# A change to a kernel

A Trainium2 kernel in Tile. Each change is traced through the code before it is run; then its result is given, and at the end why.

## The inputs

From the reference program:

~~~python
D_MODEL = 2048
BATCH = 1
SEQ = 512
DEPTH = 1
PLE_DIM = 256
SG_HEADS = 4
SG_HEAD_DIM = 128
SG_WIDTH = SG_HEADS * SG_HEAD_DIM
SG_CHUNK = 128
SC_GROUPS = 4
SC_GROUP_DIM = 128
SC_WIDTH = SC_GROUPS * SC_GROUP_DIM
SC_KERNEL = 3
GDN_HEADS = 8
GDN_HEAD_DIM = 128
GDN_WIDTH = GDN_HEADS * GDN_HEAD_DIM
GDN_CONV = 4
GDN_CHUNK = 64
MIX_WIDTH = SG_WIDTH + SC_WIDTH + GDN_WIDTH
D_FF = 4 * D_MODEL
EPS = 1e-6
IN_SIZES = (2 * SG_WIDTH, 3 * SC_WIDTH, 3 * GDN_WIDTH, GDN_WIDTH, GDN_HEADS, GDN_HEADS)
IN_COLS = int(sum(IN_SIZES))
IN_SPLITS = [int(s) for s in np.cumsum(IN_SIZES)[:-1]]
kernel_name = "hybrid_sgu_shortconv_gdn_block"
_first_inputs = setup_inputs
_narrow_inputs = setup_inputs
~~~

The reference program's inputs, by name, type and shape:

~~~text
x: float32 [1, 512, 2048]
p: float32 [1, 1, 512, 256]
norm_mix: float32 [1, 2048]
w_in: float32 [1, 2048, 6672]
sg_ln_g: float32 [1, 512]
sg_ln_b: float32 [1, 512]
sg_w: float32 [1, 4, 128, 128]
sg_b: float32 [1, 4, 128]
sc_conv: float32 [1, 3, 512]
gdn_conv: float32 [1, 4, 3072]
gdn_a_log: float32 [1, 8]
gdn_dt_bias: float32 [1, 8]
gdn_norm: float32 [1, 128]
out_norm_a: float32 [1, 512]
out_norm_b: float32 [1, 512]
w_o: float32 [1, 2048, 2048]
norm_ffn: float32 [1, 2048]
w_ff1: float32 [1, 2048, 8192]
w_ff2: float32 [1, 8192, 2048]
norm_ple: float32 [1, 2048]
w_ple_gate: float32 [1, 2048, 2048]
w_ple_proj: float32 [1, 256, 2048]
norm_final: float32 [2048]
~~~

## The kernel

This version passes the check below. Parts that the changes do not touch are left out, as marked.

~~~python
from contextlib import ExitStack
import numpy as np
import concourse.bass as bass
import concourse.tile as tile
from concourse import mybir
from concourse.masks import make_identity
from concourse._compat import with_exitstack
F32 = mybir.dt.float32
F32R = mybir.dt.float32r
U8 = mybir.dt.uint8
AF = mybir.ActivationFunctionType
ALU = mybir.AluOpType
AX = mybir.AxisListType
PSUM = bass.MemoryType.PSUM
P = 128
S = 512
NT = S // P
D = 2048
KD = D // P
DFF = 8192
H = 8
# ... lines 22 to 28 stand in the diff
    low = np.zeros((P, P), np.float32)
    for l in range(NLEV):
        b = 1 << l
        low[((i // (2 * b)) == (j // (2 * b))) & ((i & b) != 0) & ((j & b) == 0)] = l + 1
    return low
@with_exitstack
def hybrid_block(ctx: ExitStack, tc: tile.TileContext, x, p, norm_mix, w_in, sg_ln_g, sg_ln_b, sg_w,
                 sg_b, sc_conv, gdn_conv, gdn_a_log, gdn_dt_bias, gdn_norm, out_norm_a, out_norm_b,
                 w_o, norm_ffn, w_ff1, w_ff2, norm_ple, w_ple_gate, w_ple_proj, norm_final,
# ... lines 38 to 40 left out
    norm_mix, w_in, sg_ln_g, sg_ln_b, sg_w, sg_b = (a[0] for a in (norm_mix, w_in, sg_ln_g, sg_ln_b, sg_w, sg_b))
    sc_conv, gdn_conv = sc_conv[0], gdn_conv[0]
    w_o, w_ff1, w_ff2, w_ple_gate, w_ple_proj = (a[0] for a in (w_o, w_ff1, w_ff2, w_ple_gate, w_ple_proj))
    out = out[0]
    const = ctx.enter_context(tc.tile_pool(name="const", bufs=1))
    dram = ctx.enter_context(tc.tile_pool(name="dram", bufs=1, space=bass.MemoryType.DRAM))
    r1 = ctx.enter_context(tc.tile_pool(name="r1", bufs=1))
    r2 = ctx.enter_context(tc.tile_pool(name="r2", bufs=2))
    wst = ctx.enter_context(tc.tile_pool(name="wst", bufs=3))
    small = ctx.enter_context(tc.tile_pool(name="small", bufs=2))
    xt = [r2.tile([P, 2, D], F32, name="r2") for _ in range(2)]
    with tc.high_priority():
        for tt in range(NT):
            nc.sync.dma_start(xt[tt // 2][:, tt % 2], x[tt * P:(tt + 1) * P])
    ident = const.tile([P, P], F32, name="ident")
    make_identity(nc, ident)
    ones = const.tile([P, P], F32, name="ones")
    nc.vector.memset(ones, 1.0)
    triu = const.tile([P, P], F32, name="triu")
    strict = const.tile([P, P], F32, name="strict")
    nc.gpsimd.affine_select(triu, ones, pattern=[[1, P]], compare_op=ALU.is_ge, fill=0.0, base=0,
                            channel_multiplier=-1)
    nc.gpsimd.affine_select(strict, ones, pattern=[[-1, P]], compare_op=ALU.is_gt, fill=0.0, base=0,
                            channel_multiplier=1)
# ... lines 65 to 76 left out
    for nm, src in (("gcw", gdn_conv.rearrange("j (g q) -> (j g) q", q=P)),
                    ("scw", sc_conv.rearrange("j (g q) -> (j g) q", q=P)),
                    ("ona", out_norm_a.rearrange("o (g q) -> (o g) q", q=P)),
                    ("onb", out_norm_b.rearrange("o (g q) -> (o g) q", q=P)),
                    ("gno", gdn_norm), ("sgb", sg_b)):
# ... lines 82 to 90 left out
    def rstd(dst, ssq, n, count):
        ms = small.tile([P, n], F32, name="rs_ms")
        nc.vector.tensor_scalar(ms, ssq, 1.0 / count, EPS, ALU.mult, ALU.add)
        nc.gpsimd.tensor_tensor(dst, ms, mhalf[:, :n], ALU.pow)
    def bc(ap, n):
        return ap.unsqueeze(2).broadcast_to([ap.shape[0], ap.shape[1], n])
    def mid(ap, n):
        return ap.unsqueeze(1).broadcast_to([ap.shape[0], n, ap.shape[1]])
    def wload(shape, parts, dst=None):
        n = int(np.prod(shape))
        def view(t):
            t = t[:, :n]
            if len(shape) == 2:
                return t.rearrange("q (a b) -> q a b", a=shape[0])
            return t.rearrange("q (a b c) -> q a b c", a=shape[0], b=shape[1])
        raw = wst.tile([P, 1024], F32, name="wraw", bufs=2)
        if dst is None:
            dst = view(wst.tile([P, 1024], F32R, name="wh")), view(wst.tile([P, 1024], F32R, name="wl"))
        rv = view(raw)
        with tc.high_priority(offset=2000):
            for sel, src in parts:
                nc.sync.dma_start(sel(rv), src)
            nc.scalar.copy(dst[0], rv)
            nc.vector.tensor_tensor(dst[1], rv, dst[0].bitcast(F32), ALU.subtract)
        return dst
    def seg_parts(wdram, segs, k0, kc):
        parts = []
        o = 0
        for c0, c in segs:
            parts.append((lambda v, o=o, c=c: v[:, :, o:o + c],
# ... lines 121 to 126 stand in the diff
        nc.tensor.matmul(ps, al, bh, start=False, stop=stop)
    def split(dh, dl, src, scale=None):
        if scale is None:
            nc.scalar.copy(dh, src)
            nc.vector.tensor_tensor(dl, src, dh.bitcast(F32), ALU.subtract)
        else:
            nc.scalar.activation(dh, src, AF.Copy, scale=scale)
            nc.vector.scalar_tensor_tensor(dl, src, scale, dh.bitcast(F32), ALU.mult, ALU.subtract)
    def transpose_split(pool, tag, src, th, tl, kt, tt):
        ps = pool.tile([P, 4, P], F32, name=tag)
# ... lines 137 to 143 stand in the diff
    nc.tensor.transpose(ps[:, :nrows], rows[:nrows], ident[:nrows, :nrows])
    ccol = const.tile([P, P], F32, name="ccol")
    nc.vector.tensor_copy(ccol[:, :nrows], ps[:, :nrows])
    def cslice(nm):
        r0, n = cols[nm]
        return ccol[:, r0:r0 + n]
    ona, onb, gno, sgb = (cslice(nm) for nm in ("ona", "onb", "gno", "sgb"))
    scw = cslice("scw").rearrange("q (j g) -> q j g", j=3)
    gcw = cslice("gcw").rearrange("q (j g) -> q j g", j=4)
    XH = r1.tile([P, KD, S], F32R, name="XH")
# ... lines 154 to 168 stand in the diff
            for a in range(kc):
                k = k0 + a
                for b in range(nb):
                    ps = psums[b]
# ... lines 173 to 178 stand in the diff
                    for b, c in enumerate(cols)]
        return src
    def token_outer(wdram, segs, xh, xl, nk, kc, pool, tags, name, evac):
        n = sum(c for _, c in segs)
        rh = pool.tile([P, nk, n], F32R, name=tags[0])
        rl = pool.tile([P, nk, n], F32R, name=tags[1])
        for k0 in range(0, nk, kc):
            wload((kc, n), seg_parts(wdram, segs, k0, kc), dst=(rh[:, k0:k0 + kc], rl[:, k0:k0 + kc]))
        for tt in range(NT):
            ps = name()
# ... lines 189 to 196 stand in the diff
    uvg = uvp.tile([P, NT, 1024], F32, name="uvg")
    def gelu(tt, ps, o, n):
        nc.scalar.activation(uvg[:, tt, o:o + n], ps[:, :n], AF.Gelu_apprx_tanh)
    xctx = ExitStack()
    xp = xctx.enter_context(tc.tile_pool(name="xp", bufs=1))
    scr = xp.tile([P, 2, D], F32, name="scr")
    gm = scr[:, 0]
    with tc.high_priority():
        nc.scalar.dma_start(gm, norm_mix.unsqueeze(0).broadcast_to([P, D]))
    for tt in range(NT):
        xv = xt[tt // 2][:, tt % 2]
        ssq = small.tile([P, 1], F32, name="xssq")
        nc.scalar.activation(scr[:, 1], xv, AF.Square, accum_out=ssq)
        rs = small.tile([P, 1], F32, name="xrs")
        rstd(rs, ssq, 1, D)
        nc.vector.scalar_tensor_tensor(xv, xv, rs, gm, ALU.mult, ALU.mult)
        for k in range(0, KD, 4):
            transpose_split(pg, "g", xv[:, k * P:(k + 4) * P], XH, XL, k, tt)
    with tc.tile_pool(name="w0", bufs=1) as w0:
        def evac0(tt, ps):
            nc.vector.tensor_copy(ab[:, tt], ps[:, 292:308])
            gelu(tt, ps, 0, 292)
# ... lines 219 to 292 stand in the diff
        nc.scalar.activation(t2, bv, AF.Exp, scale=-1.0)
        nc.scalar.activation(nea, alog, AF.Exp)
        nc.vector.tensor_scalar(t2, t2, 1.0, None, ALU.add)
        nc.vector.reciprocal(beta, t2)
        nc.vector.tensor_scalar(t2, t1, 1.0, None, ALU.add)
        nc.scalar.activation(g, t2, AF.Ln)
        nc.vector.tensor_scalar(t2, t2, -1.0, None, ALU.add)
        nc.vector.tensor_scalar(m8, t2, 0.0, None, ALU.is_equal)
        nc.vector.tensor_scalar(t3, t2, 1e-30, None, ALU.max)
        nc.vector.reciprocal(t3, t3)
        nc.vector.tensor_tensor(g, g, t1, ALU.mult)
        nc.vector.tensor_tensor(g, g, t3, ALU.mult)
# ... lines 305 to 310 stand in the diff
        nc.tensor.matmul(ps[:, 1], strict, gf, start=True, stop=True)
# ... lines 312 to 347 stand in the diff
                nc.tensor.transpose(ps[:, n], src[:, n * P:(n + 1) * P], ident)
            return ps
        def back(src):
            return to_token(src.rearrange("q a b -> q (a b)"))
        def ssq_of(src, nm, junk=None):
            r = gd.tile([P, NT], F32, name=nm, bufs=2)
            for n in range(NT):
# ... lines 355 to 367 stand in the diff
            kps = to_token(f["k"])
            kt = gd.tile([P, NT, P], F32, name="kt", bufs=2)
            nc.scalar.copy(kt, kps)
            kss = ssq_of(kps, "kss")
            krs = gd.tile([P, NT], F32, name="krs", bufs=2)
            rstd(krs, kss, NT, 1.0)
            br = gd.tile([P, NT], F32, name="br", bufs=2)
# ... lines 375 to 384 stand in the diff
            AT = gd.tile([P, NT, P], F32, name="AT", bufs=2)
            nc.vector.scalar_tensor_tensor(AT, ps, -1.0, dec, ALU.mult, ALU.mult)
            nc.sync.dma_start(mats(atd[h]), AT)
# ... lines 388 to 402 stand in the diff
            rstd(qrs, qss, NT, 1.0)
            nc.vector.tensor_scalar(qrs, qrs, float(P) ** -0.5, None, ALU.mult)
            tb = gd.tile([nb, BASE, BASE], F32, name="tb")
            nc.gpsimd.tensor_copy(tb, eyeb)
            for j in range(BASE - 1):
                m = BASE - 1 - j
                pr = gd.tile([nb, BASE, BASE], F32, name="tbp", bufs=2)
                nc.vector.tensor_tensor(pr[:, :m, :j + 1], blk[:, j, j + 1:].unsqueeze(2).broadcast_to([nb, m, j + 1]),
# ... lines 411 to 421 stand in the diff
            nc.vector.tensor_tensor(etr, e3[:, 1, :, h], krs, ALU.mult)
            eg, el = e3[:, 0, :, h], e3[:, 2, :, h]
# ... lines 424 to 445 stand in the diff
                    w = gd.tile([P, P], F32, name="w")
# ... lines 447 to 452 stand in the diff
                nc.scalar.copy(vw, ps)
# ... lines 454 to 459 stand in the diff
                    if n:
                        nc.vector.scalar_tensor_tensor(st2, st, el[:, n:n + 1], ps, ALU.mult, ALU.add)
                    else:
                        nc.vector.tensor_copy(st2, ps)
                if n:
                    ps = pg.tile([P, P], F32, name="g")
                    nc.tensor.matmul(ps, qs, st, start=True, stop=True)
                    nc.scalar.activation(o[:, n], ps, AF.Copy, scale=eg[:, n:n + 1])
                ps = pg.tile([P, P], F32, name="g")
                nc.tensor.matmul(ps, inT[:, n], vw, start=True, stop=True)
                if n:
                    nc.vector.tensor_tensor(o[:, n], o[:, n], ps, ALU.add)
                else:
                    nc.vector.tensor_copy(o[:, n], ps)
                if n < NT - 1:
                    st = st2
            oss = ssq_of(o, "oss", junk=gd.tile([P, NT, P], F32, name="pr"))
            cc = gd.tile([P, NT], F32, name="cc", bufs=2)
            nc.vector.tensor_tensor(cc, qrs, qrs, ALU.mult)
            nc.vector.tensor_tensor(cc, cc, oss, ALU.mult)
            ors = gd.tile([P, NT], F32, name="ors", bufs=2)
# ... lines 481 to 533 stand in the diff
        return hc
    def grow(src, c):
# ... lines 536 to 547 stand in the diff
        r = res.tile([P, NT], F32, name=nm)
# ... lines 549 to 579 stand in the diff
                split(hidH[:, gq * 4 + b], hidL[:, gq * 4 + b], ps[b])
        last = ch == NCH - 1
        if last:
# ... lines 583 to 629 stand in the diff
_OUTS = [((1, 512, 2048), 'float32')]
def kernel(**inputs):
    import concourse.bacc as bacc
    from concourse.bass_utils import run_bass_kernel_spmd
    nc = bacc.Bacc("TRN2", target_bir_lowering=False, num_devices=1)
    arrays, args = {}, []
    named = [(n, np.ascontiguousarray(inputs[n])) for n in _INS] + [("lev_masks", block_levels())]
    for name, a in named:
        arrays[f"in_{name}_dram"] = a
        args.append(nc.dram_tensor(f"in_{name}_dram", a.shape, mybir.dt.from_np(a.dtype), kind="ExternalInput").ap())
    for i, (shape, dtype) in enumerate(_OUTS):
        args.append(nc.dram_tensor(f"out_{i}_dram", shape, mybir.dt.from_np(np.dtype(dtype)), kind="ExternalOutput").ap())
# ... lines 642 to 645 left out
~~~

## The check

Each version is built for the chip and then run in the instruction-level simulator with its race detector on. The run must end, and the outputs must be finite and agree with the reference within bounds. A version can fail by a data race, a semaphore race, a deadlock, NaN or inf, wrong values, a read of memory that it has not written, or a refusal by the build. The simulator fills memory that was never written with NaN and refuses most reads of bytes that still belong to an earlier tile. Tile gives a tile its slot at its first write; tiles of one tag take their slots in the order in which the code first writes them, while other ready work may be reordered; a deadlock over slots is found when the kernel is built.

## Change 1, to the kernel above

~~~diff
--- before.py
+++ after.py
@@ -22,7 +22,9 @@
 EPS = 1e-6
 SG0, SC0, QKV0, Z0, AB0 = 0, 1024, 2560, 5632, 6656
 NLEV = 7
+WAIT = 6
 BASE = 16
+PUMP = 2
 def block_levels():
     i = np.arange(P)[:, None]
     j = np.arange(P)[None, :]
@@ -121,6 +123,21 @@
                           wdram[k0 * P:(k0 + kc) * P, c0:c0 + c].rearrange("(a q) c -> q a c", q=P)))
             o += c
         return parts
+    bg = []
+    count = [0]
+    def pump():
+        for gen in list(bg):
+            try:
+                next(gen)
+            except StopIteration:
+                bg.remove(gen)
+    def drain():
+        while bg:
+            pump()
+    def tick():
+        count[0] += 1
+        if count[0] % PUMP == 0:
+            pump()
     def mm3(ps, ah, al, bh, bl, start, stop):
         nc.tensor.matmul(ps, ah, bh, start=start, stop=False)
         nc.tensor.matmul(ps, ah, bl, start=False, stop=False)
@@ -137,7 +154,7 @@
         for q in range(4):
             nc.tensor.transpose(ps[:, q], src[:, q * P:(q + 1) * P], ident)
         split(th[:, kt:kt + 4, tt * P:(tt + 1) * P], tl[:, kt:kt + 4, tt * P:(tt + 1) * P], ps)
-    pp = ExitStack()
+    pp = ctx
     pd = pp.enter_context(tc.tile_pool(name="pd", bufs=4, space=PSUM))
     pg = pp.enter_context(tc.tile_pool(name="pg", bufs=4, space=PSUM))
     ps = pg.tile([P, P], F32, name="g")
@@ -154,15 +171,18 @@
     XL = r1.tile([P, KD, S], F32R, name="XL")
     def mix(k):
         return mixH[k // 8][:, k % 8], mixL[k // 8][:, k % 8]
-    def token_major(wdram, segs, xh, xl, nk, psums, kc, sel=lambda k: k):
+    def token_major(wdram, segs, xh, xl, nk, psums, kc, order=None):
         n = sum(c for _, c in segs)
-        for k0 in range(0, nk, kc):
+        order = order or range(0, nk, kc)
+        for i, k0 in enumerate(order):
             wh, wl = wload((kc, n), seg_parts(wdram, segs, k0, kc))
             for a in range(kc):
                 k = k0 + a
                 for tt in range(NT):
                     ts = slice(tt * P, (tt + 1) * P)
-                    mm3(psums[tt][:, :n], xh(k)[:, ts], xl(k)[:, ts], wh[:, a], wl[:, a], k == 0, k == nk - 1)
+                    mm3(psums[tt][:, :n], xh(k)[:, ts], xl(k)[:, ts], wh[:, a], wl[:, a],
+                        i == 0 and a == 0, i == len(order) - 1 and a == kc - 1)
+                    tick()
     def feature_major(src, nb, nk, kc, psums):
         for k0 in range(0, nk, kc):
             wh, wl = wload((kc, nb, P), src(k0, kc))
@@ -173,6 +193,7 @@
                     nc.tensor.matmul(ps, wh[:, a, b], XH[:, k], start=k == 0, stop=False)
                     nc.tensor.matmul(ps, wl[:, a, b], XH[:, k], start=False, stop=False)
                     nc.tensor.matmul(ps, wh[:, a, b], XL[:, k], start=False, stop=k == nk - 1)
+                    tick()
     def col_blocks(w, cols):
         def src(k0, kc):
             return [(lambda v, b=b: v[:, :, b], w[k0 * P:(k0 + kc) * P, c:c + P].rearrange("(a q) c -> q a c", q=P))
@@ -189,8 +210,10 @@
             ts = slice(tt * P, (tt + 1) * P)
             for k in range(nk):
                 mm3(ps[:, :n], xh(k)[:, ts], xl(k)[:, ts], rh[:, k], rl[:, k], k == 0, k == nk - 1)
+                tick()
             evac(tt, ps)
-    gs = pp.enter_context(tc.tile_pool(name="gs", bufs=1))
+    gsp = tc.tile_pool(name="gs", bufs=1, side="right")
+    gs = gsp.__enter__()
     ab = gs.tile([P, NT, 16], F32, name="ab")
     sgctx = ExitStack()
     uvp = sgctx.enter_context(tc.tile_pool(name="uvp", bufs=1))
@@ -219,74 +242,30 @@
         token_outer(w_in, [(0, 292), (AB0, 16)], lambda k: XH[:, k], lambda k: XL[:, k], KD, 2, w0,
                     ("w0h", "w0l"), lambda: pd.tile([P, 512], F32, name="d"), evac0)
     xctx.close()
-    with tc.tile_pool(name="sg", bufs=1) as sg:
-        lng = sg.tile([P, 512], F32, name="lng")
-        nc.scalar.dma_start(lng, sg_ln_g.unsqueeze(0).broadcast_to([P, 512]))
-        lnb = sg.tile([P, 512], F32, name="lnb")
-        nc.scalar.dma_start(lnb, sg_ln_b.unsqueeze(0).broadcast_to([P, 512]))
-        sw = sg.tile([P, 4, P], F32, name="sw")
-        nc.scalar.dma_start(sw, sg_w.rearrange("h t s -> t h s"))
-        swps = pg.tile([P, 4, P], F32, name="g")
-        for h in range(4):
-            nc.tensor.transpose(swps[:, h], sw[:, h], ident)
-        swT = sg.tile([P, 4, P], F32, name="swT")
-        nc.vector.tensor_tensor(swT, swps, mid(triu, 4), ALU.mult)
-        mixH = [r2.tile([P, 8, S], F32R, name="r2")]
-        mixL = [r2.tile([P, 8, S], F32R, name="r2")]
-        for o in (292, 658):
-            ps = [pd.tile([P, 512], F32, name="d") for _ in range(NT)]
-            token_major(w_in, [(o, 366)], lambda k: XH[:, k], lambda k: XL[:, k], KD, ps, 2)
-            for tt in range(NT):
-                gelu(tt, ps[tt], o, 366)
-        vn = sg.tile([P, NT, 512], F32, name="vn")
-        for tt in range(NT):
-            v = uvg[:, tt, 512:].rearrange("q (h d) -> q h d", h=4)
-            mu = sg.tile([P, 4], F32, name="mu", bufs=2)
-            nc.vector.tensor_reduce(mu, v, AX.X, ALU.add)
-            nc.vector.tensor_scalar(mu, mu, 1.0 / P, None, ALU.mult)
-            vc = vn[:, tt].rearrange("q (h d) -> q h d", h=4)
-            nc.vector.tensor_tensor(vc, v, bc(mu, P), ALU.subtract)
-            sq = sg.tile([P, 4, P], F32, name="sgsq", bufs=2)
-            nc.scalar.activation(sq, vc, AF.Square)
-            var = sg.tile([P, 4], F32, name="var", bufs=2)
-            nc.vector.tensor_reduce(var, sq, AX.X, ALU.add)
-            rs = sg.tile([P, 4], F32, name="sgrs", bufs=2)
-            rstd(rs, var, 4, P)
-            nc.vector.tensor_tensor(vc, vc, bc(rs, P), ALU.mult)
-            nc.vector.tensor_tensor(vn[:, tt], vn[:, tt], lng, ALU.mult)
-            nc.vector.tensor_tensor(vn[:, tt], vn[:, tt], lnb, ALU.add)
-        for h in range(4):
-            hs = slice(h * P, (h + 1) * P)
-            ps = pg.tile([P, NT, P], F32, name="g")
-            nc.tensor.matmul(ps, swT[:, h], vn[:, :, hs], start=True, stop=True)
-            ya = sg.tile([P, NT, P], F32, name="ya", bufs=2)
-            nc.vector.scalar_tensor_tensor(ya, ps, sgb[:, h:h + 1], uvg[:, :, hs], ALU.add, ALU.mult)
-            sq = sg.tile([P, 4, P], F32, name="sgsq", bufs=2)
-            nc.scalar.activation(sq, ya, AF.Square)
-            var = sg.tile([P, 4], F32, name="var", bufs=2)
-            nc.vector.tensor_reduce(var, sq, AX.X, ALU.add)
-            rs = sg.tile([P, 4], F32, name="sgrs", bufs=2)
-            rstd(rs, var, 4, P)
-            nc.vector.tensor_tensor(ya, ya, bc(rs, P), ALU.mult)
-            ps = pg.tile([P, NT, P], F32, name="g")
-            for tt in range(NT):
-                nc.tensor.transpose(ps[:, tt], ya[:, tt], ident)
-            mh, ml = mix(h)
-            split(mh, ml, ps.rearrange("q a b -> q (a b)"), ona[:, h:h + 1])
-    sgctx.close()
-    mixd = [dram.tile([P, S], F32, name=f"mix{h}") for h in range(H)]
-    with tc.tile_pool(name="gd", bufs=1) as gd:
-        av, bv = ab[:, :, 0:8], ab[:, :, 8:16]
-        g = gs.tile([P, NT, H], F32, name="gg")
-        beta = gs.tile([P, NT, H], F32, name="beta")
-        e3 = gs.tile([P, 3, NT, H], F32, name="e3")
-        nbe = gs.tile([P, NT, H], F32, name="nbe")
-        sp = gs.tile([P, NT, H], F32, name="sp")
-        t1 = gs.tile([P, NT, H], F32, name="t1")
-        t2 = gs.tile([P, NT, H], F32, name="t2")
-        t3 = gs.tile([P, NT, H], F32, name="t3")
-        m8 = gs.tile([P, NT, H], U8, name="m8")
-        nea = gs.tile([P, H], F32, name="nea")
+    def mats(t):
+        return t.rearrange("(n j) i -> j n i", n=NT)[:P]
+    def diag(t):
+        v = t[:]
+        return bass.AP(tensor=v.tensor, offset=v.offset, ap=[[BASE * (P + 1), NT * P // BASE], [P, BASE], [1, BASE]])
+    av, bv = ab[:, :, 0:8], ab[:, :, 8:16]
+    g = gs.tile([P, NT, H], F32, name="gg")
+    beta = gs.tile([P, NT, H], F32, name="beta")
+    e3 = gs.tile([P, 3, NT, H], F32, name="e3")
+    nbe = gs.tile([P, NT, H], F32, name="nbe")
+    sp = gs.tile([P, NT, H], F32, name="sp")
+    t1 = gs.tile([P, NT, H], F32, name="t1")
+    t2 = gs.tile([P, NT, H], F32, name="t2")
+    t3 = gs.tile([P, NT, H], F32, name="t3")
+    m8 = gs.tile([P, NT, H], U8, name="m8")
+    nea = gs.tile([P, H], F32, name="nea")
+    decd = [dram.tile([P, NT * P], F32, name=f"dec{h}") for h in range(H)]
+    atd = [dram.tile([NT * (P + 1), P], F32, name=f"at{h}") for h in range(H)]
+    td = [dram.tile([NT * (P + 1), P], F32, name=f"td{h}") for h in range(H)]
+    eyeb = gs.tile([NT * P // BASE, BASE, BASE], F32, name="eyeb")
+    nc.vector.memset(eyeb, 0.0)
+    for i in range(BASE):
+        nc.vector.memset(eyeb[:, i, i:i + 1], 1.0)
+    def prep():
         nc.vector.tensor_tensor(sp, av, mid(dtb, NT), ALU.add)
         nc.scalar.activation(t1, sp, AF.Abs)
         nc.scalar.activation(t1, t1, AF.Exp, scale=-1.0)
@@ -305,6 +284,8 @@
         nc.vector.copy_predicated(g, m8, t1)
         nc.vector.scalar_tensor_tensor(g, sp, 0.0, g, ALU.max, ALU.add)
         nc.vector.scalar_tensor_tensor(g, g, -1.0, mid(nea, NT), ALU.mult, ALU.mult)
+        for _ in range(8):
+            yield
         ps = pg.tile([P, 3, NT * H], F32, name="g")
         gf = g.rearrange("q a b -> q (a b)")
         nc.tensor.matmul(ps[:, 0], triu, gf, start=True, stop=True)
@@ -312,36 +293,93 @@
         nc.tensor.matmul(ps[:, 2], ones, gf, start=True, stop=True)
         nc.scalar.activation(e3.rearrange("q a b c -> q a (b c)"), ps, AF.Exp)
         nc.vector.scalar_tensor_tensor(nbe, beta, -1.0, e3[:, 0], ALU.mult, ALU.mult)
+        zero = sg.tile([P, NT, P], F32, name="de", bufs=2)
+        nc.gpsimd.memset(zero, 0.0)
+        for h in range(H):
+            nc.sync.dma_start(mats(td[h]), zero)
+        for h in range(H):
+            gmask = sg.tile([P, NT, P], F32, name="gmk", bufs=2)
+            nc.gpsimd.tensor_tensor(gmask, mid(triu, NT), bc(g[:, :, h], P), ALU.mult)
+            yield
+            yield
+            ps = pg.tile([P, NT, P], F32, name="g")
+            nc.tensor.matmul(ps, strict, gmask, start=True, stop=True)
+            dec = sg.tile([P, NT, P], F32, name="de", bufs=2)
+            nc.scalar.activation(dec, ps, AF.Exp)
+            nc.gpsimd.tensor_tensor(dec, dec, mid(triu, NT), ALU.mult)
+            nc.sync.dma_start(decd[h], dec.rearrange("q a b -> q (a b)"))
+            yield
+    sg = sgctx.enter_context(tc.tile_pool(name="sg", bufs=1))
+    if True:
+        lng = sg.tile([P, 512], F32, name="lng")
+        nc.scalar.dma_start(lng, sg_ln_g.unsqueeze(0).broadcast_to([P, 512]))
+        lnb = sg.tile([P, 512], F32, name="lnb")
+        nc.scalar.dma_start(lnb, sg_ln_b.unsqueeze(0).broadcast_to([P, 512]))
+        sw = sg.tile([P, 4, P], F32, name="sw")
+        nc.scalar.dma_start(sw, sg_w.rearrange("h t s -> t h s"))
+        swps = pg.tile([P, 4, P], F32, name="g")
+        for h in range(4):
+            nc.tensor.transpose(swps[:, h], sw[:, h], ident)
+        swT = sg.tile([P, 4, P], F32, name="swT")
+        nc.vector.tensor_tensor(swT, swps, mid(triu, 4), ALU.mult)
+        mixH = [r2.tile([P, 8, S], F32R, name="r2")]
+        mixL = [r2.tile([P, 8, S], F32R, name="r2")]
+        bg.append(prep())
+        for o in (292, 658):
+            ps = [pd.tile([P, 512], F32, name="d") for _ in range(NT)]
+            token_major(w_in, [(o, 366)], lambda k: XH[:, k], lambda k: XL[:, k], KD, ps, 2)
+            for tt in range(NT):
+                gelu(tt, ps[tt], o, 366)
+    def sgu():
+        vn = sg.tile([P, NT, 512], F32, name="vn")
+        for tt in range(NT):
+            v = uvg[:, tt, 512:].rearrange("q (h d) -> q h d", h=4)
+            mu = sg.tile([P, 4], F32, name="mu", bufs=2)
+            nc.vector.tensor_reduce(mu, v, AX.X, ALU.add)
+            nc.vector.tensor_scalar(mu, mu, 1.0 / P, None, ALU.mult)
+            vc = vn[:, tt].rearrange("q (h d) -> q h d", h=4)
+            nc.vector.tensor_tensor(vc, v, bc(mu, P), ALU.subtract)
+            sq = sg.tile([P, 4, P], F32, name="sgsq", bufs=2)
+            nc.scalar.activation(sq, vc, AF.Square)
+            var = sg.tile([P, 4], F32, name="var", bufs=2)
+            nc.vector.tensor_reduce(var, sq, AX.X, ALU.add)
+            rs = sg.tile([P, 4], F32, name="sgrs", bufs=2)
+            rstd(rs, var, 4, P)
+            nc.vector.tensor_tensor(vc, vc, bc(rs, P), ALU.mult)
+            nc.vector.tensor_tensor(vn[:, tt], vn[:, tt], lng, ALU.mult)
+            nc.vector.tensor_tensor(vn[:, tt], vn[:, tt], lnb, ALU.add)
+            yield
+            yield
+        for h in range(4):
+            hs = slice(h * P, (h + 1) * P)
+            yield
+            ps = pg.tile([P, NT, P], F32, name="g")
+            nc.tensor.matmul(ps, swT[:, h], vn[:, :, hs], start=True, stop=True)
+            ya = sg.tile([P, NT, P], F32, name="ya", bufs=2)
+            nc.vector.scalar_tensor_tensor(ya, ps, sgb[:, h:h + 1], uvg[:, :, hs], ALU.add, ALU.mult)
+            sq = sg.tile([P, 4, P], F32, name="sgsq", bufs=2)
+            nc.scalar.activation(sq, ya, AF.Square)
+            var = sg.tile([P, 4], F32, name="var", bufs=2)
+            nc.vector.tensor_reduce(var, sq, AX.X, ALU.add)
+            rs = sg.tile([P, 4], F32, name="sgrs", bufs=2)
+            rstd(rs, var, 4, P)
+            nc.vector.tensor_tensor(ya, ya, bc(rs, P), ALU.mult)
+            yield
+            yield
+            yield
+            ps = pg.tile([P, NT, P], F32, name="g")
+            for tt in range(NT):
+                nc.tensor.transpose(ps[:, tt], ya[:, tt], ident)
+            mh, ml = mix(h)
+            split(mh, ml, ps.rearrange("q a b -> q (a b)"), ona[:, h:h + 1])
+    mixd = [dram.tile([P, S], F32, name=f"mix{h}") for h in range(H)]
+    gctx = ExitStack()
+    if True:
         def conv(dst, src, taps, n, c):
             nc.scalar.activation(dst, src, AF.Copy, scale=taps[:, n - 1, c:c + 1])
             for j in range(1, n):
                 nc.vector.scalar_tensor_tensor(dst[:, j:], src[:, :S - j], taps[:, n - 1 - j, c:c + 1], dst[:, j:],
                                                ALU.mult, ALU.add)
-        def mats(t):
-            return t.rearrange("(n j) i -> j n i", n=NT)[:P]
-        def diag(t):
-            v = t[:]
-            return bass.AP(tensor=v.tensor, offset=v.offset, ap=[[BASE * (P + 1), NT * P // BASE], [P, BASE], [1, BASE]])
-        decd = [dram.tile([P, NT * P], F32, name=f"dec{h}") for h in range(H)]
-        atd = [dram.tile([NT * (P + 1), P], F32, name=f"at{h}") for h in range(H)]
-        td = [dram.tile([NT * (P + 1), P], F32, name=f"td{h}") for h in range(H)]
-        zero = gd.tile([P, NT, P], F32, name="T")
-        nc.gpsimd.memset(zero, 0.0)
-        for h in range(H):
-            nc.sync.dma_start(mats(td[h]), zero)
-        eyeb = gs.tile([NT * P // BASE, BASE, BASE], F32, name="eyeb")
-        nc.vector.memset(eyeb, 0.0)
-        for i in range(BASE):
-            nc.vector.memset(eyeb[:, i, i:i + 1], 1.0)
-        for h in range(H):
-            gmask = gd.tile([P, NT, P], F32, name="tmp", bufs=2)
-            nc.gpsimd.tensor_tensor(gmask, mid(triu, NT), bc(g[:, :, h], P), ALU.mult)
-            ps = pg.tile([P, NT, P], F32, name="g")
-            nc.tensor.matmul(ps, strict, gmask, start=True, stop=True)
-            dec = gd.tile([P, NT, P], F32, name="dec", bufs=2)
-            nc.scalar.activation(dec, ps, AF.Exp)
-            nc.gpsimd.tensor_tensor(dec, dec, mid(triu, NT), ALU.mult)
-            nc.sync.dma_start(decd[h], dec.rearrange("q a b -> q (a b)"))
         def to_token(src):
             ps = pg.tile([P, NT, P], F32, name="g")
             for n in range(NT):
@@ -355,13 +393,16 @@
                 nc.scalar.activation(src[:, n] if junk is None else junk[:, n], src[:, n], AF.Square,
                                      accum_out=r[:, n:n + 1])
             return r
-        def gdn1(h, psq, psk, psv):
-            f = {}
-            for nm, ps, c in (("k", psk, 8 + h), ("q", psq, h), ("v", psv, 16 + h)):
-                a = gd.tile([P, S], F32, name="f" + nm, bufs=1 if nm == "v" else 2)
-                conv(a, ps, gcw, 4, c)
-                nc.scalar.activation(a, a, AF.Silu)
-                f[nm] = a
+        def front(c, nm, ps):
+            a = gd.tile([P, S], F32, name="f" + nm, bufs=1 if nm == "v" else 2)
+            conv(a, ps, gcw, 4, c["h"] + {"q": 0, "k": 8, "v": 16}[nm])
+            nc.scalar.activation(a, a, AF.Silu)
+            c[nm] = a
+        def gate_z(c, ps):
+            c["z"] = gd.tile([P, S], F32, name="zs", bufs=2)
+            nc.scalar.activation(c["z"], ps, AF.Silu)
+        def gdn(c):
+            h, f = c["h"], c
             bt = beta[:, :, h]
             dec = gd.tile([P, NT, P], F32, name="dec", bufs=2)
             nc.sync.dma_start(dec.rearrange("q a b -> q (a b)"), decd[h])
@@ -375,10 +416,12 @@
             nc.vector.tensor_tensor(br, bt, krs, ALU.mult)
             kb = gd.tile([P, NT, P], F32, name="tmp", bufs=2)
             nc.vector.tensor_tensor(kb, kt, bc(br, P), ALU.mult)
+            yield
             ps = back(kb)
             kbT = gd.tile([P, NT, P], F32, name="tmp", bufs=2)
             nc.scalar.copy(kbT, ps)
             nc.vector.tensor_tensor(dec, dec, bc(krs, P), ALU.mult)
+            yield
             ps = pg.tile([P, NT, P], F32, name="g")
             for n in range(NT):
                 nc.tensor.matmul(ps[:, n], f["k"][:, n * P:(n + 1) * P], kbT[:, n], start=True, stop=True)
@@ -388,15 +431,20 @@
             nb = NT * P // BASE
             blk = gd.tile([nb, BASE, BASE], F32, name="blk")
             nc.sync.dma_start(blk, diag(atd[h]))
+            yield
             ps = pg.tile([P, NT, P], F32, name="g")
             for n in range(NT):
                 nc.tensor.matmul(ps[:, n], f["k"][:, n * P:(n + 1) * P], f["q"][:, n * P:(n + 1) * P],
                                  start=True, stop=True)
             inT = gd.tile([P, NT, P], F32, name="inT", bufs=2)
             nc.vector.tensor_tensor(inT, ps, dec, ALU.mult)
+            yield
+            while "v" not in f:
+                yield
             ps = to_token(f["v"])
             vb = gd.tile([P, NT, P], F32, name="vb", bufs=2)
             nc.vector.tensor_tensor(vb, ps, bc(bt, P), ALU.mult)
+            yield
             ps = to_token(f["q"])
             qss = ssq_of(ps, "qss")
             qrs = gd.tile([P, NT], F32, name="qrs", bufs=2)
@@ -411,11 +459,10 @@
                                         tb[:, j, :j + 1].unsqueeze(1).broadcast_to([nb, m, j + 1]), ALU.mult)
                 nc.vector.tensor_tensor(tb[:, j + 1:, :j + 1], tb[:, j + 1:, :j + 1], pr[:, :m, :j + 1], ALU.add)
             nc.sync.dma_start(diag(td[h]), tb)
-            return dict(f, h=h, kt=kt, krs=krs, qrs=qrs, AT=AT, inT=inT, vb=vb)
-        def gdn2(c, psz):
-            h, kt, krs, qrs, AT, inT, vb = (c[n] for n in ("h", "kt", "krs", "qrs", "AT", "inT", "vb"))
-            zs = gd.tile([P, S], F32, name="zs")
-            nc.scalar.activation(zs, psz, AF.Silu)
+            for _ in range(WAIT):
+                yield
+            while h and not done[h - 1]:
+                yield
             nber = gd.tile([P, NT], F32, name="nber", bufs=2)
             nc.vector.tensor_tensor(nber, nbe[:, :, h], krs, ALU.mult)
             etr = gd.tile([P, NT], F32, name="etr", bufs=2)
@@ -424,22 +471,28 @@
             T = gd.tile([P, NT, P], F32, name="T")
             nc.sync.dma_start(T, mats(td[h]))
             U = gd.tile([P, NT, P], F32, name="U")
+            yield
+            yield
             nc.scalar.copy(U, back(T))
             for l in range(BASE.bit_length() - 1, NLEV):
+                yield
                 ps = pg.tile([P, NT, P], F32, name="g")
                 for n in range(NT):
                     nc.tensor.matmul(ps[:, n], AT[:, n], T[:, n], start=True, stop=True)
                 pr = gd.tile([P, NT, P], F32, name="pr")
                 nc.scalar.copy(pr, ps)
+                yield
                 ps = pg.tile([P, NT, P], F32, name="g")
                 for n in range(NT):
                     nc.tensor.matmul(ps[:, n], U[:, n], pr[:, n], start=True, stop=True)
                 nc.vector.copy_predicated(T, mid(lev[:, l - 4], NT), ps)
+                yield
                 nc.scalar.copy(U, back(T))
             o = gd.tile([P, NT, P], F32, name="o")
             st = None
             for n in range(NT):
-                ks, qs = c["k"][:, n * P:(n + 1) * P], c["q"][:, n * P:(n + 1) * P]
+                ks, qs = f["k"][:, n * P:(n + 1) * P], f["q"][:, n * P:(n + 1) * P]
+                yield
                 if n:
                     ps = pg.tile([P, P], F32, name="g")
                     nc.tensor.matmul(ps, ks, st, start=True, stop=True)
@@ -447,6 +500,7 @@
                     nc.vector.scalar_tensor_tensor(w, ps, nber[:, n:n + 1], vb[:, n], ALU.mult, ALU.add)
                 else:
                     w = vb[:, 0]
+                yield
                 ps = pg.tile([P, P], F32, name="g")
                 nc.tensor.matmul(ps, U[:, n], w, start=True, stop=True)
                 vw = gd.tile([P, P], F32, name="vw")
@@ -454,6 +508,7 @@
                 if n < NT - 1:
                     vt = gd.tile([P, P], F32, name="vt")
                     nc.vector.tensor_scalar(vt, ps, etr[:, n:n + 1], None, ALU.mult)
+                    yield
                     ps = pg.tile([P, P], F32, name="g")
                     nc.tensor.matmul(ps, kt[:, n], vt, start=True, stop=True)
                     st2 = gd.tile([P, P], F32, name="st", bufs=2)
@@ -481,53 +536,95 @@
             rstd(ors, cc, NT, P)
             nc.vector.tensor_tensor(ors, ors, qrs, ALU.mult)
             nc.vector.tensor_tensor(o, o, bc(ors, P), ALU.mult)
+            for _ in range(3):
+                yield
             ps = back(o)
+            zs = f["z"]
             nc.vector.scalar_tensor_tensor(zs, ps.rearrange("q a b -> q (a b)"), gno, zs, ALU.mult, ALU.mult)
             nc.sync.dma_start(mixd[h], zs)
+            done[h] = True
+        done = [False] * H
+        gd = None
         for h in range(H):
+            c = {"h": h}
             ps = [pd.tile([P, S], F32, name="d") for _ in range(2)]
+            if h == 0:
+                drain()
+                bg.append(sgu())
             feature_major(col_blocks(w_in, [QKV0 + 1024 + h * P, QKV0 + h * P]), 2, KD, 4, ps)
-            ps2 = [pd.tile([P, S], F32, name="d") for _ in range(2)]
-            feature_major(col_blocks(w_in, [QKV0 + 2048 + h * P, Z0 + h * P]), 2, KD, 4, ps2)
-            gdn2(gdn1(h, ps[1], ps[0], ps2[0]), ps2[1])
-        for gi in range(4):
-            ps = [pd.tile([P, S], F32, name="d") for _ in range(3)]
-            feature_major(col_blocks(w_in, [SC0 + 512 * i + gi * P for i in range(3)]), 3, KD, 2, ps)
-            gcs = gd.tile([P, S], F32, name="fq", bufs=2)
-            nc.scalar.copy(gcs, ps[1])
-            nc.vector.tensor_tensor(gcs, gcs, ps[2], ALU.mult)
-            y = gd.tile([P, S], F32, name="fq", bufs=2)
-            conv(y, gcs, scw, 3, gi)
+            if h == 0:
+                drain()
+                sgctx.close()
+                sct = tc.tile_pool(name="sct", bufs=1, side="right")
+                sc = sct.__enter__()
+                gd = gctx.enter_context(tc.tile_pool(name="gd", bufs=1))
+            while h > 1 and not done[h - 2]:
+                pump()
+            front(c, "k", ps[0])
+            front(c, "q", ps[1])
+            bg.append(gdn(c))
+            ps = [pd.tile([P, S], F32, name="d") for _ in range(2)]
+            feature_major(col_blocks(w_in, [QKV0 + 2048 + h * P, Z0 + h * P]), 2, KD, 4, ps)
+            front(c, "v", ps[0])
+            gate_z(c, ps[1])
+        def short_conv(gi, ps):
+            t = sc.tile([P, S], F32, name="st", bufs=2)
+            nc.scalar.copy(t, ps[1])
+            nc.vector.tensor_tensor(t, t, ps[2], ALU.mult)
+            y = sc.tile([P, S], F32, name="sy")
+            conv(y, t, scw, 3, gi)
             nc.vector.tensor_tensor(y, y, ps[0], ALU.mult)
-            sq = gd.tile([P, S], F32, name="fv")
+            sq = sc.tile([P, S], F32, name="st", bufs=2)
             nc.scalar.activation(sq, y, AF.Square)
+            for _ in range(4):
+                yield
             sps = pg.tile([P, S], F32, name="g")
             nc.tensor.matmul(sps, ones, sq, start=True, stop=True)
-            rs = gd.tile([P, S], F32, name="fq", bufs=2)
+            rs = sc.tile([P, S], F32, name="st", bufs=2)
             nc.scalar.activation(rs, sps, AF.Sqrt, bias=eps, scale=1.0 / P)
             nc.vector.reciprocal(rs, rs)
             nc.vector.tensor_tensor(y, y, rs, ALU.mult)
             mh, ml = mix(4 + gi)
             split(mh, ml, y, onb[:, gi:gi + 1])
-    pp.close()
-    pd = ctx.enter_context(tc.tile_pool(name="pe", bufs=8, space=PSUM))
-    res = ctx.enter_context(tc.tile_pool(name="res", bufs=1))
-    r2b = ctx.enter_context(tc.tile_pool(name="r2b", bufs=2))
-    mixH.append(r2b.tile([P, 8, S], F32R, name="r2"))
-    mixL.append(r2b.tile([P, 8, S], F32R, name="r2"))
-    for h in range(H):
-        mt = res.tile([P, S], F32, name="hg", bufs=2)
-        nc.sync.dma_start(mt, mixd[h])
-        split(*mix(8 + h), mt)
+        for gi in range(4):
+            ps = [pd.tile([P, S], F32, name="d") for _ in range(3)]
+            feature_major(col_blocks(w_in, [SC0 + 512 * i + gi * P for i in range(3)]), 3, KD, 2, ps)
+            if gi == 1:
+                drain()
+                gctx.close()
+                r2b = ctx.enter_context(tc.tile_pool(name="r2b", bufs=2))
+                res = ctx.enter_context(tc.tile_pool(name="res", bufs=1))
+                mixH.append(r2b.tile([P, 8, S], F32R, name="r2"))
+                mixL.append(r2b.tile([P, 8, S], F32R, name="r2"))
+                for h in range(H):
+                    mt = res.tile([P, S], F32, name="hg", bufs=2)
+                    nc.sync.dma_start(mt, mixd[h])
+                    split(*mix(8 + h), mt)
+            gen = short_conv(gi, ps)
+            next(gen)
+            bg.append(gen)
     hs = []
-    for tt in range(NT):
-        t = res.tile([P, D], F32, name=f"h{tt}")
-        nc.scalar.dma_start(t, x[tt * P:(tt + 1) * P])
-        hs.append(t)
+    def load_residual():
+        yield from ()
+        sct.__exit__(None, None, None)
+        gsp.__exit__(None, None, None)
+        hp = ctx.enter_context(tc.tile_pool(name="hp", bufs=1))
+        for tt in range(NT):
+            t = hp.tile([P, D], F32, name=f"h{tt}")
+            nc.scalar.dma_start(t, x[tt * P:(tt + 1) * P])
+            hs.append(t)
+    def chain(*gens):
+        for gen in gens:
+            yield from gen
+    last = bg.pop()
+    bg.append(chain(last, load_residual()))
     XH = r1.tile([P, KD, S], F32R, name="XH")
     XL = r1.tile([P, KD, S], F32R, name="XL")
-    def bank():
-        return pd.tile([P, 512], F32, name="d")
+    sets = [0]
+    def banks(n=NT):
+        pool, nm = ((pd, "d"), (pg, "g"))[sets[0] % 2]
+        sets[0] += 1
+        return [pool.tile([P, 512], F32, name=nm) for _ in range(n)], pool, nm
     def accumulate(tt, c, ps):
         hc = hs[tt][:, c * 512:(c + 1) * 512]
         nc.vector.tensor_tensor(hc, hc, ps, ALU.add)
@@ -536,12 +633,20 @@
         t = res.tile([P, 512], F32, name="gr")
         nc.scalar.dma_start(t, src[:, c * 512:(c + 1) * 512].broadcast_to([P, 512]))
         return t
-    def residual(tt, c, ps, ss, gr):
-        hc = accumulate(tt, c, ps)
-        nc.scalar.activation(ps, hc, AF.Square, accum_out=ss[:, tt, c:c + 1])
-        hg = res.tile([P, 512], F32, name="hg", bufs=2)
-        nc.gpsimd.tensor_tensor(hg, hc, gr, ALU.mult)
-        transpose_split(pd, "d", hg, XH, XL, c * 4, tt)
+    def residual(c, ps, pool, nm, ss, gr):
+        for tt in range(NT):
+            hc = accumulate(tt, c, ps[tt])
+            nc.scalar.activation(ps[tt], hc, AF.Square, accum_out=ss[:, tt, c:c + 1])
+        def rest():
+            hgs = {}
+            for tt in range(NT + 1):
+                if tt < NT:
+                    hgs[tt] = res.tile([P, 512], F32, name="hg", bufs=2)
+                    nc.vector.tensor_tensor(hgs[tt], hs[tt][:, c * 512:(c + 1) * 512], gr, ALU.mult)
+                if tt:
+                    transpose_split(pool, nm, hgs[tt - 1], XH, XL, c * 4, tt - 1)
+                yield
+        bg.append(rest())
     def rcols(ss, nm):
         s1 = res.tile([P, NT], F32, name=nm + "s")
         nc.vector.tensor_reduce(s1, ss, AX.X, ALU.add)
@@ -549,31 +654,40 @@
         rstd(r, s1, NT, D)
         return r
     ss = res.tile([P, NT, 4], F32, name="ss1")
+    pairs = [0, 2, 4, 8, 10, 12, 14, 6]
     for c in range(4):
-        ps = [bank() for _ in range(NT)]
-        token_major(w_o, [(c * 512, 512)], lambda k: mix(k)[0], lambda k: mix(k)[1], KD, ps, 2)
         gr = grow(norm_ffn, c)
-        for tt in range(NT):
-            residual(tt, c, ps[tt], ss, gr)
-    rf = rcols(ss, "rf")
+        ps, pool, nm = banks()
+        token_major(w_o, [(c * 512, 512)], lambda k: mix(k)[0], lambda k: mix(k)[1], KD, ps, 2, pairs)
+        if c == 0:
+            drain()
+        residual(c, ps, pool, nm, ss, gr)
     rb = res.tile([P, S], F32, name="rb")
-    diag = res.tile([P, NT, P], F32, name="hg", bufs=2)
-    nc.vector.tensor_tensor(diag, mid(ident, NT), bc(rf, P), ALU.mult)
-    ps = bank()
-    nc.tensor.matmul(ps, ones, diag, start=True, stop=True)
-    nc.scalar.copy(rb, ps)
-    ss = res.tile([P, NT, 4], F32, name="ss2")
-    XH0, XL0 = XH, XL
+    def scale_row():
+        rf = rcols(ss, "rf")
+        yield
+        dg = res.tile([P, NT, P], F32, name="hg", bufs=2)
+        nc.vector.tensor_tensor(dg, mid(ident, NT), bc(rf, P), ALU.mult)
+        yield
+        yield
+        ps = pd.tile([P, S], F32, name="d")
+        nc.tensor.matmul(ps, ones, dg, start=True, stop=True)
+        nc.scalar.copy(rb, ps)
+    last = bg.pop()
+    bg.append(chain(last, scale_row()))
+    ss2 = res.tile([P, NT, 4], F32, name="ss2")
     NCH = DFF // 1024
     for ch in range(NCH):
         hidH = r2.tile([P, 8, S], F32R, name="r2")
         hidL = r2b.tile([P, 8, S], F32R, name="r2")
         for gq in range(2):
-            ps = [bank() for _ in range(4)]
+            ps, pool, nm = banks()
             c0 = ch * 1024 + gq * 512
             def src(k0, kc):
                 return [(lambda v: v, w_ff1[k0 * P:(k0 + kc) * P, c0:c0 + 512].rearrange("(a q) (b c) -> q a b c", q=P, c=P))]
             feature_major(src, 4, KD, 2, ps)
+            if ch == 0 and gq == 0:
+                drain()
             for b in range(4):
                 nc.vector.scalar_tensor_tensor(ps[b], ps[b], 0.0, rb, ALU.max, ALU.mult)
                 nc.scalar.activation(ps[b], ps[b], AF.Square)
@@ -583,47 +697,77 @@
             XH = r1.tile([P, KD, S], F32R, name="XH")
             XL = r1.tile([P, KD, S], F32R, name="XL")
         for c in range(4):
-            ps = [bank() for _ in range(NT)]
+            gr = grow(norm_ple, c) if last else None
+            ps, pool, nm = banks()
             token_major(w_ff2[ch * 1024:(ch + 1) * 1024], [(c * 512, 512)], lambda k: hidH[:, k], lambda k: hidL[:, k], 8, ps, 2)
-            gr = grow(norm_ple, c) if last else None
-            for tt in range(NT):
-                if last:
-                    residual(tt, c, ps[tt], ss, gr)
-                else:
+            if last:
+                residual(c, ps, pool, nm, ss2, gr)
+            else:
+                for tt in range(NT):
                     accumulate(tt, c, ps[tt])
-    rp = rcols(ss, "rp")
-    ss = res.tile([P, NT, 4], F32, name="ss3")
-    pHL = r2.tile([P, 4, S], F32R, name="r2")
-    ptok = r2.tile([P, 4, D // 2], F32, name="r2")
-    gr = ptok[:, 1:3].rearrange("q a b -> q (a b)")
-    nc.scalar.dma_start(gr, norm_final.unsqueeze(0).broadcast_to([P, D]))
-    ptok = ptok[:, 0].rearrange("q (a b) -> q a b", a=NT)
-    nc.scalar.dma_start(ptok, p.rearrange("(a q) c -> q a c", q=P))
+    rp = res.tile([P, NT], F32, name="rp")
+    def scale_cols():
+        s1 = res.tile([P, NT], F32, name="rps")
+        nc.vector.tensor_reduce(s1, ss2, AX.X, ALU.add)
+        rstd(rp, s1, NT, D)
+        yield
+    bg.append(scale_cols())
+    ss = res.tile([P, NT, 5], F32, name="ss3")
+    pk = r2.tile([P, 8, S], F32R, name="r2")
+    pjs = r2b.tile([P, 2, NT, 512], F32, name="r2")
+    pH, pL = pk[:, 0:2], pk[:, 2:4]
+    pt, pool, nm = banks(2)
     for k in range(2):
-        ps = pd.tile([P, NT, P], F32, name="d")
+        ptok = res.tile([P, NT, P], F32, name="hg", bufs=2)
+        nc.scalar.dma_start(ptok, p.rearrange("(a q) c -> q a c", q=P)[:, :, k * P:(k + 1) * P])
+        ps = pt[k].rearrange("q (a b) -> q a b", a=NT)
         for tt in range(NT):
-            nc.tensor.transpose(ps[:, tt], ptok[:, tt, k * P:(k + 1) * P], ident)
-        split(pHL[:, k], pHL[:, 2 + k], ps.rearrange("q a b -> q (a b)"))
-    for c in range(4):
-        ps = [bank() for _ in range(NT)]
-        token_major(w_ple_proj, [(c * 512, 512)], lambda k: pHL[:, k], lambda k: pHL[:, 2 + k], 2, ps, 2)
-        pj = r2b.tile([P, NT, 512], F32, name="r2")
+            nc.tensor.transpose(ps[:, tt], ptok[:, tt], ident)
+        split(pH[:, k], pL[:, k], pt[k])
+    def ple(c):
+        ps, pool, nm = banks()
+        token_major(w_ple_proj, [(c * 512, 512)], lambda k: pH[:, k], lambda k: pL[:, k], 2, ps, 2)
         for tt in range(NT):
-            nc.scalar.copy(pj[:, tt], ps[tt])
-        ps = [bank() for _ in range(NT)]
-        token_major(w_ple_gate, [(c * 512, 512)], lambda k: XH[:, k], lambda k: XL[:, k], KD, ps, 2)
+            nc.scalar.copy(pjs[:, c % 2, tt], ps[tt])
+    def finish(tt, c0, n, i, ps, gr):
+        pj = pjs[:, (c0 // 512) % 2, tt, c0 % 512:c0 % 512 + n]
+        hc = hs[tt][:, c0:c0 + n]
+        nc.scalar.activation(ps[:, :n], ps[:, :n], AF.Sigmoid, scale=rp[:, tt:tt + 1])
+        nc.vector.tensor_tensor(pj, pj, ps[:, :n], ALU.mult)
+        nc.vector.tensor_tensor(hc, hc, pj, ALU.add)
+        nc.scalar.activation(ps[:, :n], hc, AF.Square, accum_out=ss[:, tt, i:i + 1])
+        nc.vector.tensor_tensor(hc, hc, gr[:, c0 % 512:c0 % 512 + n], ALU.mult)
+    xh, xl = lambda k: XH[:, k], lambda k: XL[:, k]
+    ple(0)
+    ple(1)
+    for c0, n, i in ((0, 512, 0), (512, 512, 1), (1024, 512, 2), (1536, 256, 3)):
+        if i in (1, 2):
+            ple(i + 1)
+        gr = grow(norm_final.unsqueeze(0), c0 // 512)
+        ps, pool, nm = banks()
+        token_major(w_ple_gate, [(c0, n)], xh, xl, KD, ps, 2 if n == 512 else 4)
         for tt in range(NT):
-            nc.scalar.activation(ps[tt], ps[tt], AF.Sigmoid, scale=rp[:, tt:tt + 1])
-            nc.vector.tensor_tensor(pj[:, tt], pj[:, tt], ps[tt], ALU.mult)
-            hc = accumulate(tt, c, pj[:, tt])
-            nc.scalar.activation(ps[tt], hc, AF.Square, accum_out=ss[:, tt, c:c + 1])
+            finish(tt, c0, n, i, ps[tt], gr)
+    drain()
+    rh = r2.tile([P, KD, 256], F32R, name="r2")
+    rl = r2b.tile([P, KD, 256], F32R, name="r2")
+    for k0 in range(0, KD, 4):
+        wload((4, 256), seg_parts(w_ple_gate, [(1792, 256)], k0, 4), dst=(rh[:, k0:k0 + 4], rl[:, k0:k0 + 4]))
+    ps, pool, nm = banks()
     for tt in range(NT):
+        ts = slice(tt * P, (tt + 1) * P)
+        for k in range(KD):
+            mm3(ps[tt][:, :256], xh(k)[:, ts], xl(k)[:, ts], rh[:, k], rl[:, k], k == 0, k == KD - 1)
+        finish(tt, 1792, 256, 4, ps[tt], gr)
         s1 = small.tile([P, 1], F32, name="fs")
         nc.vector.tensor_reduce(s1, ss[:, tt], AX.X, ALU.add)
-        r = small.tile([P, 1], F32, name="fr")
-        rstd(r, s1, 1, D)
-        nc.vector.scalar_tensor_tensor(hs[tt], hs[tt], r, gr, ALU.mult, ALU.mult)
-        nc.sync.dma_start(out[tt * P:(tt + 1) * P], hs[tt])
+        rr = small.tile([P, 1], F32, name="fr")
+        rstd(rr, s1, 1, D)
+        ht = hs[tt]
+        nc.scalar.activation(ht[:, :768], ht[:, :768], AF.Copy, scale=rr)
+        nc.sync.dma_start(out[tt * P:(tt + 1) * P, :768], ht[:, :768])
+        nc.vector.tensor_scalar(ht[:, 768:], ht[:, 768:], rr, None, ALU.mult)
+        nc.scalar.dma_start(out[tt * P:(tt + 1) * P, 768:], ht[:, 768:])
 _INS = ['x', 'p', 'norm_mix', 'w_in', 'sg_ln_g', 'sg_ln_b', 'sg_w', 'sg_b', 'sc_conv', 'gdn_conv',
         'gdn_a_log', 'gdn_dt_bias', 'gdn_norm', 'out_norm_a', 'out_norm_b', 'w_o', 'norm_ffn', 'w_ff1',
         'w_ff2', 'norm_ple', 'w_ple_gate', 'w_ple_proj', 'norm_final']
~~~

### Trace

1. Hunks in order.
 - Constants `WAIT`, `PUMP` added; generator helpers `pump`, `drain`, `tick` added.
 - PSUM pools: `pp = ctx`, so `pd` (4 banks) and `pg` (4 banks) now live to the end.
 - `token_major` takes `order`; the matmul loops call `tick()`.
 - Pool `gs` moves to the right side; `prep` and `sgu` become background generators; pool `sg` joins `sgctx`.
 - `gdn1`/`gdn2` become `gdn(c)` with `front` and `gate_z`; short conv becomes a generator on pool `sct`.
 - Pool `pe` (8 banks) is removed; `banks()` alternates `pd`/"d" and `pg`/"g"; `r2b`, `res`, `hp` open at new points.
 - `residual` defers its transposes into `rest`; `scale_row` builds `rb` in the background; the tail (`ple`, `finish`, last 256 columns) is rewritten.

2. Pool nesting. Left side: `uvp`, `sg` close in `sgctx.close()`, then `gd` opens and closes at `gi == 1`, then `r2b`, `res`, `hp`. Right side: `gs`, then `sct`; `load_residual` exits `sct` first and `gsp` second. Both sides are last-in first-out.

3. Space after `hp`: r1 64 KiB, r2 32, wst 32, r2b 32, hp 32, res about 8 plus small tiles. The old code held the same tiles in `res` (h0..h3 32, hg 4, gr 2, rb 2), so growth is small. The `gd` phase: 128 KiB base, `gd` about 53, `sct` about 8, const and `gs` about 8: about 197 of 208. No refusal seen here.

4. `prep` under the `sg` token loops. The foreground holds four `pd` banks; `prep` writes only `pg`. Its `h` loop reads `g`, written in its first part. Each `token_major` gives 16*4 = 64 ticks, 32 pumps; two give 64. `prep` takes 8 + 8*3 = 32 yields, and `drain()` at `h == 0` finishes any rest. The `zero` tile fills `td[h]` before the `diag(td[h])` write in program order, and that overlap is tracked as a dependency. Closed.

5. Head loop. Do single-buffer tiles block? `fv` has one slot: it is enough that `gdn(h-1)` emits `to_token(f["v"])` before `front(c, "v", ...)` of head h. `gdn(h-1)` has its v by the end of iteration h-1, then the first feature loop of head h gives 16*2 = 32 ticks, 16 pumps, and the second 16 more; the v read is about six pumps in. `fk`, `fq`, `zs` have two slots, and `while h > 1 and not done[h - 2]: pump()` emits every read of head h-2 first. `T`, `U`, `o` come after `while h and not done[h - 1]`. The background takes `pg` banks only, the foreground `pd` only. This part builds.

6. Short conv. `next(gen)` runs through the last read of `ps` before the first yield, so three `pd` banks are released each time; `sps` is a `pg` tile. At `gi == 1`, `drain()` needs no `pd` bank. Closed.

7. w_o loop and `pairs`. The eight pairs cover k = 0..15, with 6 last, so `mix(7)`, written by the last short conv about five pumps in, is emitted before its read. The `start` flag is set on `i == 0 and a == 0` and `stop` on the last pair. Banks: `sets[0]` = 0 gives c=0 `pd`, c=1 `pg`, c=2 `pd`, c=3 `pg`. The remaining short conv uses `pg` while c=0 holds `pd`: fine. `rest` of c=0 uses `pd` while c=1 holds `pg`; `rest` of c=1 uses `pg` while c=2 holds `pd`; `rest` of c=2 uses `pd` while c=3 holds `pg`. Each is the opposite pool, so none starves.

8. FFN start. After c=3, `sets[0]` is 4. `bg` holds `chain(rest(c=3), scale_row())`. `rest(c=3)` uses `pg`. At ch=0, gq=0, `ps, pool, nm = banks()` evaluates index 4 % 2 = 0: four tiles from `pd`, name "d", and `pd` has `bufs=4`. Does `scale_row` ask for a bank of the same pool? It does: `ps = pd.tile([P, S], F32, name="d")`, followed by `nc.tensor.matmul(ps, ones, dg, ...)`.

9. First-write order. `feature_major(src, 4, KD, 2, ps)` writes all four "d" tiles at k=0, ticking once per b; a pump comes every second tick, so two pumps per k. Pumps 1 to 5 are the five yields of `rest`; pump 6 runs `rcols` and yields; pump 7 makes `dg`; pump 8 passes the second yield; pump 9 writes the new "d" tile, at k=4. By then all four banks hold open accumulation groups. Hence the fifth tile follows `ps[0]` to `ps[3]` in tag order and needs one of them released.

10. When can one be released? The last accessors of `ps[b]` in ch=0, gq=0 are `nc.vector.scalar_tensor_tensor(ps[b], ps[b], 0.0, rb, ALU.max, ALU.mult)`, the Square and `split(...)`. The first reads `rb`. Its sole writer is `nc.scalar.copy(rb, ps)` in `scale_row`, which reads the fifth tile. So: matmul to the fifth tile waits for the release of a `ps[b]`; that release waits for the evacuation; the evacuation waits for `rb`; `rb` waits for the matmul. The cycle is closed.

11. Can any order avoid it? The `drain()` after `feature_major` only emits leftovers, and would put the fifth tile behind the same four as well. Scheduling other ready work early does not help, since same-tag first writes stay in code order and each of the four `ps[b]` has an `rb` reader. The accumulations on TensorE behind that matmul cannot finish either. The earlier "d" tiles of c=2, used by `residual` and `rest`, are all released by then, which still leaves exactly four slots for five tiles.

12. Tail, briefly. `scale_cols` uses no PSUM. `rest` for the last w_ff2 column uses the pool of its own `banks()` call, and the next call, `banks(2)`, takes the other. `pjs` parity reuse is ordered by tile dependencies. Nothing here would be met before step 10.

13. Ranking: a slot cycle on `pd`/"d" between the four ch=0 accumulators and the tile of `scale_row`, present on every schedule, and found as the kernel is built. No operand or space fault was found ahead of it. The forecast is a deadlock.

Verdict before the run: it deadlocks (chance of passing: 3 in 100).

### Result

The version deadlocked.

~~~text
DeadlockException: Deadlock detected!
Tile gr_15781 (needed by I-15782, InstDMACopy from kernel.py::634) is waiting for a slot of tag 'gr' (without tag= or offset=, a tile's tag is its name) of pool 'res' (bufs=1); all of that tag's slots are held by gr_15647.
Tile d_7960 (needed by I-7961, InstMatmult from kernel.py::674) is waiting for a slot of tag 'd' (without tag= or offset=, a tile's tag is its name) of pool 'pd' (bufs=4); all of that tag's slots are held by d_7840, d_7841, d_7842, d_7843.
Tile wh_8502 (needed by I-8505, InstTensorCopy from kernel.py::115) is waiting for a slot of tag 'wh' (without tag= or offset=, a tile's tag is its name) of pool 'wst' (bufs=3); all of that tag's slots are held by wh_8412, wh_8442, wh_8472.
Tile wraw_8569 (needed by I-8572, InstDMACopy from kernel.py::114) is waiting for a slot of tag 'wraw' (without tag= or offset=, a tile's tag is its name) of pool 'wst' (bufs=2); all of that tag's slots are held by wraw_8501, wraw_8539.
If the tiles on a line above must be live at the same time, raise bufs= for their tag or give some of them another tag.
  line 786, in kernel: with tile.TileContext(nc) as tc:
~~~

## Trying a fix

Steps 8 to 10 found this fault. The message's `d_7960` is the tile of `scale_row`; `d_7840` to `d_7843` are the four first feed-forward accumulators, whose release needs `rb`. The `wh`, `wraw` and `gr` lines are work stalled behind. That tile needs the idle pool `pg`.

~~~diff
--- before.py
+++ after.py
@@ -671,5 +671,5 @@
         yield
         yield
-        ps = pd.tile([P, S], F32, name="d")
+        ps = pg.tile([P, S], F32, name="g")
         nc.tensor.matmul(ps, ones, dg, start=True, stop=True)
         nc.scalar.copy(rb, ps)
~~~

The `rb` matmul now takes a "g" slot while the foreground holds the four "d" slots, and `drain()` emits it before the next `banks()` call takes "g". Its predecessors there are released by `residual` and `split`. No space is added. The main risk is the tail, never reached before: `ple(0)` and the last `rest` both use "g", but the `ple(0)` copies do not depend on `rest`, so that is a wait and no cycle. Chance of passing: 86 in 100.

The patched version passed the check.

The build, the simulated run and the values are confirmed, and with them the tail that the forecast feared; the patched version was not run on a chip. The patch cures the fault: the `rb` matmul no longer waits for a bank whose evacuation needs `rb`. One sentence of the try is wrong: it is pump 9 at k=4, inside `feature_major`, that emits that matmul, and the later `drain()` would only emit what the pumps had left. It gives up little: the tile now shares the four "g" slots with the transposes of `rest`. The background overlap stays, and the code shows no second place to mend.

## Why change 1 failed

Two rules decide the case: a tile takes its slot at its first write, in code order within a tag, and the slot comes free only after the last access of the tile that holds it. Both the check's text and the message bear on it. Before the change, `rb` was computed from a `bank()` of an eight-bank pool ahead of the first feed-forward group's tiles, so its tile never stood behind a reader of `rb`.

On a chip. The build stops while the instructions are being ordered, so no program exists and nothing reaches a chip.

The trace in hindsight. The forecast before the run was right, and steps 8 to 10 decided it; pump 9 at k=4 recounts correctly.

False: step 3, "`sct` about 8": "st" has two slots and "sy" one, which makes 6 KiB. Step 5, "about six pumps in": the read waits for `front(c, "v", ps[0])`, so it comes with the first pump after it, the 17th of that generator. Step 7, "about five pumps in": four, since `next(gen)` already reached the first of the four yields. Step 11, "cannot finish either": the held wh_8412 to wh_8472 lie, by id spacing, past that group's weights, so its matmuls were likely ordered and only its evacuation was stuck.

Step 12 stops early: after `banks(2)`, `ple(0)` returns to the pool of the pending `rest`. The patched version keeps that and passes. Step 3's totals rest partly on left-out const lines.

To carry over. When a background generator is pumped inside a loop whose foreground holds every slot of a tag, check each tile it requests from that tag: if the evacuation of every tile that holds a slot reads what the generator computes from that tile, the slots form a cycle. Follow the alternating pool choice by its counter to the exact call.
